# A change to a kernel

A Trainium2 kernel in Tile. Each change is traced through the code before it is run; then its result is given, and at the end why.

## The inputs

From the reference program:

~~~python
D_MODEL = 1024
BATCH = 1
SEQ = 1024
DEPTH = 2
N_A_LAYERS = (DEPTH + 1) // 2
N_B_LAYERS = DEPTH - N_A_LAYERS
HEAD_DIM = 64
N_HEADS = D_MODEL // HEAD_DIM
N_KV = 4
GQA_R = N_HEADS // N_KV
KV_DIM = N_KV * HEAD_DIM
NUM_BUCKETS = 32
MAX_DISTANCE = 2048
CMP_BLOCK = 32
CMP_STRIDE = 16
CMP_HIDDEN = 256
SEL_BLOCK = 64
SEL_TOPN = 8
SEL_Q_CHUNK = 16
FORCE_BONUS = 100.0
WIN = 256
BAND_BLOCK = 128
DILATIONS = ((128, 1), (512, 4), (2048, 16))
N_DIL = len(DILATIONS)
FFN_HIDDEN = -(-8 * D_MODEL // (3 * 256)) * 256
RMS_EPS = 1e-6
NEG_INF = -1e30
A_IN_DIM = D_MODEL + 6 * KV_DIM + 3 * N_HEADS
B_Q_DIM = N_DIL * D_MODEL
SHARED_KV_DIM = N_DIL * 2 * KV_DIM
kernel_name = "yoco_nsa_dilated_hybrid"
_drawn_inputs = setup_inputs
def setup_inputs(seed: int = 0) -> dict:
    key = jax.random.key(seed)
    ks = jax.random.split(key, 20)
    f32 = jnp.float32
    nrm = lambda k, shape, s: s * jax.random.normal(k, shape, f32)
    w = lambda k, shape, fan_in: jax.random.normal(k, shape, f32) * fan_in ** -0.5
    gain = lambda k, shape: 1.0 + 0.05 * jax.random.normal(k, shape, f32)
    cmp_in = CMP_BLOCK * HEAD_DIM
    return {
        "x": jax.random.normal(ks[0], (BATCH, SEQ, D_MODEL), f32),
        "rel_bias": nrm(ks[1], (NUM_BUCKETS, N_HEADS), 0.5),
        "norm_mix": gain(ks[2], (DEPTH, D_MODEL)),
        "norm_ffn": gain(ks[3], (DEPTH, D_MODEL)),
        "a_w_in": w(ks[4], (N_A_LAYERS, D_MODEL, A_IN_DIM), D_MODEL),
        "a_b_gate": nrm(ks[5], (N_A_LAYERS, 3 * N_HEADS), 0.1),
        "a_pe_k": nrm(ks[6], (N_A_LAYERS, CMP_BLOCK, HEAD_DIM), 0.1),
        "a_w1_k": w(ks[7], (N_A_LAYERS, cmp_in, CMP_HIDDEN), cmp_in),
        "a_w2_k": w(ks[8], (N_A_LAYERS, CMP_HIDDEN, HEAD_DIM), CMP_HIDDEN),
        "a_pe_v": nrm(ks[9], (N_A_LAYERS, CMP_BLOCK, HEAD_DIM), 0.1),
        "a_w1_v": w(ks[10], (N_A_LAYERS, cmp_in, CMP_HIDDEN), cmp_in),
        "a_w2_v": w(ks[11], (N_A_LAYERS, CMP_HIDDEN, HEAD_DIM), CMP_HIDDEN),
        "a_w_out": w(ks[12], (N_A_LAYERS, D_MODEL, D_MODEL), D_MODEL),
        "kv_norm": gain(ks[13], (D_MODEL,)),
        "kv_w": w(ks[14], (D_MODEL, SHARED_KV_DIM), D_MODEL),
        "b_w_q": w(ks[15], (N_B_LAYERS, D_MODEL, B_Q_DIM), D_MODEL),
        "b_w_out": w(ks[16], (N_B_LAYERS, D_MODEL, D_MODEL), D_MODEL),
        "ffn_w_up": w(ks[17], (DEPTH, D_MODEL, 2 * FFN_HIDDEN), D_MODEL),
        "ffn_w_down": w(ks[18], (DEPTH, FFN_HIDDEN, D_MODEL), FFN_HIDDEN),
        "final_norm": gain(ks[19], (D_MODEL,)),
    }
def setup_inputs(seed=0):
    import zlib
    import numpy as np
    out = dict(_drawn_inputs(seed))
    spreads = {}
    factors = {'norm_mix': 3.182, 'a_b_gate': 5.109, 'a_pe_k': 8.0, 'kv_norm': 5.706}
    for name, (base, spread) in spreads.items():
        noise = np.random.default_rng([zlib.crc32(name.encode()), seed]).standard_normal(out[name].shape)
        drawn = base * np.exp(spread * noise) if base else spread * noise
        out[name] = __import__('jax').numpy.asarray(drawn.astype(out[name].dtype))
    for name, factor in factors.items():
        out[name] = (out[name] * factor).astype(out[name].dtype)
    return out
~~~

## The kernel

This version passes the check below. Parts that the changes do not touch are left out, as marked.

~~~python
import math
from contextlib import ExitStack
import numpy as np
import concourse.bass as bass
import concourse.tile as tile
from concourse import mybir
from concourse._compat import with_exitstack
F32 = mybir.dt.float32
F32R = mybir.dt.float32r
BF = mybir.dt.bfloat16
AF = mybir.ActivationFunctionType
OP = mybir.AluOpType
AX = mybir.AxisListType
PS = bass.MemoryType.PSUM
DR = bass.MemoryType.DRAM
S = 1024
D = 1024
NT = S // 128
KC = D // 128
H = 16
G = 4
DH = 64
FH = 2816
NJ = FH // 128
BIG = 1e30
NS, NP = 3, 3
LA, L1, L2 = 1151, 511, 255
WA, W1, W2 = 1152, 512, 256
# ... lines 29 to 44 left out
    d1 = 255 - np.arange(L1)
# ... lines 46 to 65 left out
    def __init__(self, tag, shape, dtype, where):
        self.tag, self.shape, self.dtype = tag, shape, dtype
        self.slots = [p for p, n in where for _ in range(n)]
        self.i = 0
    def tile(self):
        k = self.i % len(self.slots)
        self.i += 1
        return self.slots[k].tile(self.shape, self.dtype, name=f"{self.tag}{k}", bufs=1)
@with_exitstack
def trunk(ctx, tc, I, out, dbg=None):
    nc = tc.nc
    def pool(c, name, side="left", space=None):
        if space is not None:
            return c.enter_context(tc.tile_pool(name=name, bufs=1, space=space,
                                                **({} if space is DR else {"reuse_waits": "tile"})))
        return c.enter_context(tc.tile_pool(name=name, bufs=1, side=side, reuse_waits="tile"))
    f32 = lambda ap: ap.bitcast(F32)
    x_in = I["x"].rearrange("b s d -> (b s) d")
    out_v = out.rearrange("b s d -> (b s) d")
    dram = pool(ctx, "dram", space=DR)
    cst = pool(ctx, "cst")
    def dump(name, ap):
        if dbg is not None and name in dbg:
            nc.sync.dma_start(dbg[name], ap)
    ident = cst.tile([128, 128], F32, name="ident")
    nc.sync.dma_start(ident, I["ident"])
    eps = cst.tile([128, 1], F32, name="eps")
    nc.vector.memset(eps, 1e-6)
    def gain(name, ap):
        t = cst.tile([128, KC], F32, name=name)
        nc.gpsimd.dma_start(t, ap.rearrange("(k p) -> p k", p=128))
        return t
    g_mix = [gain(f"gmix{i}", I["norm_mix"][i]) for i in range(2)]
    g_ffn = [gain(f"gffn{i}", I["norm_ffn"][i]) for i in range(2)]
    g_kv = gain("gkv", I["kv_norm"])
    def split(H_, L_, src, scale=None):
        if scale is None:
            nc.scalar.activation(H_, src, AF.Copy)
            nc.vector.tensor_sub(L_, src, f32(H_))
        else:
            nc.scalar.activation(H_, src, AF.Copy, scale=scale)
            nc.vector.scalar_tensor_tensor(L_, src, scale, f32(H_), op0=OP.mult, op1=OP.subtract)
    class Weights:
        def __init__(self, where):
            self.rings = [Ring(t, [128, 1024], d, [(p, n[j]) for p, n in where])
                          for j, (t, d) in enumerate((("wraw", F32), ("wh", F32R), ("wl", F32R)))]
        def load(self, src, a, n, gains=None):
            raw, wh, wl = (r.tile() for r in self.rings)
            v = lambda t: t[:, :a * n].rearrange("p (a n) -> p a n", n=n)
            self.last = nc.sync.dma_start(v(raw), src.rearrange("(a p) n -> p a n", p=128))
            if gains is not None:
                nc.gpsimd.tensor_mul(v(raw), v(raw), gains.unsqueeze(2).to_broadcast([128, a, n]))
            split(wh[:, :a * n], wl[:, :a * n], raw[:, :a * n])
# ... lines 119 to 129 stand in the diff
        ss = p.tile([128, 1], F32, name="nss", bufs=4)
        nc.scalar.activation(junk, xt, AF.Square, accum_out=ss)
        rs = p.tile([128, 1], F32, name="nrs", bufs=4)
        nc.scalar.activation(rs, ss, AF.Sqrt, bias=eps, scale=1.0 / D)
        nc.vector.reciprocal(rs, rs)
        return rs
    def norm_to_hT(p, psp, xget, gains, hH, hL):
        for hf in range(2):
            xs = []
            for t in range(4 * hf, 4 * hf + 4):
                xt = xget(t)
                xn = p.tile([128, D], F32, name="nxn", bufs=4)
                rs = row_scale(p, xt, xn)
                nc.vector.tensor_scalar(xn, xt, rs, None, op0=OP.mult)
                xs.append(xn)
            for k in range(KC):
                pt = mmtile(psp)
                for i in range(4):
                    nc.tensor.transpose(pt[:, i * 128:(i + 1) * 128], xs[i][:, k * 128:(k + 1) * 128], ident)
                split(hH[k][:, hf * 512:(hf + 1) * 512], hL[k][:, hf * 512:(hf + 1) * 512], pt,
                      None if gains is None else gains[:, k:k + 1])
    def alloc_hT(p):
        return ([p.tile([128, S], F32R, name=f"hH{k}") for k in range(KC)],
                [p.tile([128, S], F32R, name=f"hL{k}") for k in range(KC)])
    def proj_T(psp, w, hT, evac):
        (wh, wl), (hH, hL) = w, hT
        for hf in range(2):
            ps = mmtile(psp)
            tk = slice(hf * 512, (hf + 1) * 512)
            for k in range(KC):
                mm3(ps, (wh[:, k], wl[:, k]), (hH[k][:, tk], hL[k][:, tk]), k == 0, k == KC - 1)
            evac(ps, hf)
    def tok_proj(psp, ws, n, hT, tokens, evac):
        hH, hL = hT
        for t in range(NT):
            ps = mmtile(psp)
            tk = tokens(t)
            for k in range(KC):
                mm3(ps[:, :n], (hH[k][:, tk], hL[k][:, tk]), ws[k], k == 0, k == KC - 1)
            evac(t, ps)
    def wide(weights, src, n, na, gains=None):
        ws, k = [], 0
# ... lines 172 to 178 left out
    natural = lambda t: slice(t * 128, (t + 1) * 128)
    NL = LA + L1 + L2
    sA = dram.tile([H, 128 * (WA + 1)], F32, name="sA")
    sR = dram.tile([H, NL], F32, name="sR")
    s1 = dram.tile([H, 128 * (W1 + 2)], F32, name="s1")
    s2 = dram.tile([H, 128 * (W2 + 1)], F32, name="s2")
# ... lines 185 to 192 left out
        for lo in range(0, NL, 512):
# ... lines 194 to 200 left out
    def bias_skewed(t, lo, n, pitch, h, prev):
        a, r = t[:], sR[:]
        dst = bass.AP(tensor=a.tensor, offset=a.offset + h * a.ap[0][0], ap=[[a.ap[0][0], 4], [pitch, 128], [1, n]])
        src = bass.AP(tensor=r.tensor, offset=r.offset + h * NL + lo, ap=[[NL, 4], [0, 128], [1, n]])
        with after(prev):
            nc.sync.dma_start(dst, src)
# ... lines 207 to 210 left out
        ps = psp.tile([128, 512], F32, name="pt", bufs=NP)
# ... lines 212 to 218 left out
    def evac_o(p, po, dst):
        ov = po[:].rearrange("p (c e q) -> p c e q", e=2, q=128)
        tmp = p.tile([128, 2, 128], F32, name="ot", bufs=2)
        for e in range(2):
            own, oth = slice(64 * e, 64 * e + 64), slice(64 - 64 * e, 128 - 64 * e)
            nc.scalar.activation(tmp[own], ov[oth, :, e, :], AF.Copy)
            nc.vector.tensor_add(dst[own], ov[own, :, e, :], tmp[own])
    def pipelined(jobs, lag=1):
        waiting = []
        for j in jobs:
            waiting.append(j())
            if len(waiting) > lag:
                waiting.pop(0)()
        for b in waiting:
            b()
    def store_heads(dst, t, cols):
        for b in range(2):
            for z in range(2):
                nc.gpsimd.dma_start(dst(b, z)[:, cols], f32(t[z][b * 64:(b + 1) * 64]))
    qS = dram.tile([H, 128, S], F32, name="qS")
    kS = dram.tile([2, G, 2, DH, S], F32, name="kS")
# ... lines 240 to 246 stand in the diff
    vc = ares.tile([128, G, 128], F32R, name="vc")
    hctx = ExitStack()
    hT = alloc_hT(pool(hctx, "hTa", "right"))
    ppctx = ExitStack()
    psp = pool(ppctx, "pp", space=PS)
    with ExitStack() as c:
        wts = Weights([(pool(c, "pw", "right"), (3, 5, 5))])
        with ExitStack() as c2:
            np_ = pool(c2, "pn")
            def xget(t):
                xt = np_.tile([128, D], F32, name="nx", bufs=3)
                nc.sync.dma_start(xt, x_in[t * 128:(t + 1) * 128])
                return xt
            norm_to_hT(np_, psp, xget, g_mix[0], *hT)
        cctx = ExitStack()
        cp = pool(cctx, "pc")
        st = pool(c, "pst", "right")
        def evac_c(kc2, ch):
            def f(ps, hf):
                for b in range(2):
                    g = 2 * ch + b
                    src = ps[b * 64:(b + 1) * 64]
# ... lines 269 to 274 left out
        def blocks_proj(i):
            kc2 = cp.tile([128, G, S + 16], F32, name="kc2")
            nc.gpsimd.memset(kc2[:, :, S - 1:], 0.0)
            for ch in range(2):
                c0 = 1024 + 256 * i + 128 * ch
# ... lines 280 to 309 left out
                hl = cp.tile([128, 2, 256], F32R, name="hl")
# ... lines 311 to 325 left out
            def f(t, ps):
                vt = st.tile([128, G, 128], F32R, name="vt", bufs=2)
                split(vt[:, :, 0:64], vt[:, :, 64:128], ps[:, :256].rearrange("p (g d) -> p g d", d=64))
                nc.gpsimd.dma_start(vS[i, t], f32(vt))
                if i == 1:
                    nc.vector.tensor_copy(gates[:, t, :], ps[:, 256:304])
# ... lines 332 to 335 left out
        steps = compress(0, kc2, wts)
# ... lines 337 to 345 left out
        for _ in steps:
# ... lines 347 to 349 left out
            def f(ps, hf):
                t = [st.tile([128, 512], F32R, name=n, bufs=2) for n in ("sth", "stl")]
                split(*t, ps)
                store_heads(lambda b, z: kS[i, 2 * ch + b, z], t, slice(hf * 512, (hf + 1) * 512))
            return f
        def evac_q(ch):
            def f(ps, hf):
                t = [st.tile([128, 512], F32R, name=n, bufs=2) for n in ("sth", "stl")]
                split(*t, ps, -DH ** -0.5)
                store_heads(lambda b, z: qS[2 * ch + b, z * 64:(z + 1) * 64], t, slice(hf * 512, (hf + 1) * 512))
# ... lines 360 to 365 left out
        steps = compress(1, kc2, wts)
# ... lines 367 to 371 left out
        for _ in steps:
# ... lines 373 to 378 left out
        for ch in range(2, 8):
# ... lines 380 to 382 left out
    oT = pool(oT_ctx, "oTa", "right").tile([128, KC, S], F32, name="oT")
    with ExitStack() as c:
        kB = pool(c, "aB")
        wk = pool(c, "aw")
        psp = pool(c, "ap", space=PS)
# ... lines 388 to 403 left out
        def load_group(g):
            Q, T, TW = [], [], []
            K = [[rK.tile() for _ in range(2)] for _ in range(2)]
# ... lines 407 to 435 left out
        def cmp_job(g, t):
            Q, T, TW, C, K, V = grp[g]
# ... lines 438 to 478 left out
                s2_ = wk.tile([128, 16], F32, name="s2", bufs=2)
# ... lines 480 to 482 left out
                mt = psp.tile([128, 512], F32, name="pt", bufs=NP)
# ... lines 484 to 487 left out
            dg = wk.tile([128, 4], F32, name="dg", bufs=3)
# ... lines 489 to 496 left out
        def dense_job(g, t, br, hp):
            Q, T, TW, C, K, V = grp[g]
# ... lines 499 to 526 left out
            for e in range(2):
                nc.scalar.activation(P[:, e, :n], P[:, e, :n], AF.Exp, bias=mm[:, e:e + 1], scale=-1.0,
                                     accum_out=sm[:, e:e + 1])
# ... lines 530 to 533 left out
            def back():
                po = po_[g, t]
                for b0 in range(0, nb, 2):
                    bs = range(b0, min(b0 + 2, nb))
                    th, tl = transposed(wk, psp, [P[:, e, b * 128:(b + 1) * 128] for b in bs for e in range(2)], 128)
                    for i, b in enumerate(bs):
                        last = br == 1 and b == nb - 1
                        cs = slice(i * 256, (i + 1) * 256)
                        o_ = po[:, hp * 256:(hp + 1) * 256]
                        v_ = V[br - 1][:, k0 + b, :]
                        nc.tensor.matmul(o_, v_, th[:, cs], start=False, stop=False, skip_group_check=True)
                        nc.tensor.matmul(o_, v_, tl[:, cs], start=False, stop=last, skip_group_check=True)
                if br == 1 and hp == 1:
                    evac_o(wk, po, oT[:, 2 * g:2 * g + 2, tok(t)])
            return back
        def jobs():
            load_group(0)
            yield lambda: cmp_job(*units[0])
            for i, u in enumerate(units):
                if u[1] == 1 and u[0] + 1 < G:
                    load_group(u[0] + 1)
                yield lambda: dense_job(*u, 2, 0)
                if i + 1 < len(units):
                    yield lambda: cmp_job(*units[i + 1])
                yield lambda: dense_job(*u, 2, 1)
                yield lambda: dense_job(*u, 1, 0)
# ... lines 560 to 686 stand in the diff
        psp = pool(c, "bp", space=PS)
        crows = [bB.tile([128, S], F32R, name=f"crow{i}") for i in range(2)]
        rs_f = wk.tile([128, 4, 128], F32, name="rows", bufs=1)
        nc.sync.dma_start(rs_f, I["rowsel"])
        rowsel = bB.tile([128, 4, 128], F32R, name="rowsel")
        nc.vector.tensor_copy(rowsel, rs_f)
        for crow in crows:
            for a in range(2):
                nc.scalar.activation(crow[:, a * 512:(a + 1) * 512], rs_f, AF.Copy, scale=0.0)
        rQ = [Ring(f"Q{i}", [128, S], F32R, [(bB if i == 0 else bA, 4)]) for i in range(3)]
        rK = [Ring(f"K{i}", [128, S], F32R, [(bB if i == 0 else bA, 2)]) for i in range(3)]
        rV = [Ring(f"V{i}", [128, NT, 128], F32R, [(bB if i == 0 else bA, 1)]) for i in range(3)]
        rT0 = Ring("T0", [128, 256], F32, [(bB, 5)])
        rT12 = Ring("T12", [128, 384], F32, [(bA, 4), (bB, 4)])
        grp = {}
        def load(i, g):
            Q = [rQ[i].tile() for _ in range(4)]
            K = [rK[i].tile() for _ in range(2)]
            V = rV[i].tile()
# ... lines 706 to 712 left out
        def load_T12(g, e):
            T = []
# ... lines 715 to 731 left out
            P = wk.tile([128, 2, 384], F32, name="P", bufs=4)
# ... lines 733 to 793 left out
                px = psp.tile([128, 512], F32, name="pt", bufs=NP)
# ... lines 795 to 799 left out
            px = psp.tile([128, 512], F32, name="pt", bufs=NP)
# ... lines 801 to 805 left out
            cc = wk.tile([128, NT, 8], F32, name="cc", bufs=2)
# ... lines 807 to 820 left out
                px = psp.tile([128, 512], F32, name="pt", bufs=NP)
# ... lines 822 to 830 left out
                        px = psp.tile([128, 512], F32, name="pt", bufs=NP)
# ... lines 832 to 835 left out
        def jobs():
# ... lines 837 to 842 left out
            for g in range(G):
                grp["st", g] = (wk.tile([128, NT, 8], F32, name="st12", bufs=2),
                                wk.tile([128, NT, 8], F32, name="st0", bufs=2),
                                wk.tile([128, 2, S], F32, name="o12", bufs=2))
                for r in range(8):
# ... lines 848 to 851 left out
                    if r == 1:
                        load(0, g)
                        load_T0(g)
                merges[g] = merge(g)
                for t in range(NT):
                    for hp in range(2):
                        yield lambda: near_job(g, t, hp)
                    if t in (2, 4):
                        next(merges[g])
                    if t == 1 and g + 1 < G:
                        loads12(g + 1)
        merges = {}
        pipelined(jobs())
        for _ in merges[G - 1]:
# ... lines 866 to 882 stand in the diff
def kernel(**inputs):
    import concourse.bacc as bacc
    from concourse.bass_utils import run_bass_kernel_spmd
    nc = bacc.Bacc("TRN2", target_bir_lowering=False, num_devices=1)
    arrays, aps = {}, {}
    consts = shape_constants()
    for name in _INS + list(consts):
        a = np.ascontiguousarray(inputs[name] if name in _INS else consts[name])
# ... lines 891 to 897 stand in the diff
~~~

## The check

Each version is built for the chip and then run in the instruction-level simulator with its race detector on. The run must end, and the outputs must be finite and agree with the reference within bounds. A version can fail by a data race, a semaphore race, a deadlock, NaN or inf, wrong values, a read of memory that it has not written, or a refusal by the build. The simulator fills memory that was never written with NaN and refuses most reads of bytes that still belong to an earlier tile. Tile gives a tile its slot at its first write; tiles of one tag take their slots in the order in which the code first writes them, while other ready work may be reordered; a deadlock over slots is found when the kernel is built.

## Change 1, to the kernel above

~~~diff
--- before.py
+++ after.py
@@ -119,11 +119,11 @@
             return v(wh), v(wl)
     def after(prev):
         return tc.issue_after(prev.ins) if prev is not None else ExitStack()
-    def mm3(ps, lhs, rhs, first, last):
+    def mm3(ps, lhs, rhs, first, last, shared=False):
         (lh, ll), (rh, rl) = lhs, rhs
-        nc.tensor.matmul(ps, lh, rh, start=first, stop=False)
-        nc.tensor.matmul(ps, lh, rl, start=False, stop=False)
-        nc.tensor.matmul(ps, ll, rh, start=False, stop=last)
+        nc.tensor.matmul(ps, lh, rh, start=first, stop=False, skip_group_check=bool(shared))
+        nc.tensor.matmul(ps, lh, rl, start=False, stop=False, skip_group_check=bool(shared))
+        nc.tensor.matmul(ps, ll, rh, start=False, stop=last, skip_group_check=bool(shared))
     def mmtile(psp):
         return psp.tile([128, 512], F32, name="mm", bufs=4)
     def row_scale(p, xt, junk):
@@ -240,7 +240,7 @@
     vS = dram.tile([2, NT, 128, G, 128], F32, name="vS")
     W = I["a_w_in"][0]
     actx, oT_ctx, kctx = ExitStack(), ExitStack(), ExitStack()
-    ares = pool(actx, "ares", "right")
+    ares = pool(actx, "ares")
     gates = ares.tile([128, NT, 48], F32, name="gates")
     kcH = ares.tile([128, G, DH], F32R, name="kcH")
     kcL = ares.tile([128, G, DH], F32R, name="kcL")
@@ -560,127 +560,498 @@
                 yield lambda: dense_job(*u, 1, 1)
         pipelined(jobs())
     kctx.close()
+    actx.close()
     dump("oT", oT)
-    def out_proj(weights, psp, hT, xr, w):
-        hH, hL = hT
-        for hf in range(2):
-            for k in range(KC):
-                tk = slice(hf * 512, (hf + 1) * 512)
-                split(hH[k][:, tk], hL[k][:, tk], oT[:, k, tk])
-        for hf in range(2):
-            ws = wide(weights, w[:, hf * 512:(hf + 1) * 512], 512, 2)
-            def evac(t, ps):
-                xs = xr[:, t, hf * 512:(hf + 1) * 512]
-                nc.vector.tensor_add(xs, xs, ps)
-            tok_proj(psp, ws, 512, hT, natural, evac)
-    def ffn(p, weights, psp, hT, xr, layer):
+    class Pairs:
+        def __init__(self, p, n):
+            self.p, self.n = p, n
+        def __call__(self, src, eng=None):
+            h, l = [self.p.tile([128, 512], F32R, name=n_, bufs=self.n) for n_ in ("ph", "pl")]
+            nc.scalar.activation(h, src, AF.Copy)
+            (eng or nc.vector).tensor_sub(l, src, f32(h))
+            return h, l
+    class Turns:
+        def __init__(self, parts):
+            self.parts, self.i = parts, 0
+        def __call__(self):
+            self.i += 1
+            return self.parts[(self.i - 1) % len(self.parts)]
+    def part(t, i):
+        return t[0][:, i * 128:(i + 1) * 128], t[1][:, i * 128:(i + 1) * 128]
+    def staged(steps):
+        run = None
+        for prep in steps:
+            nxt = prep()
+            if run is not None:
+                run()
+            run = nxt
+        run()
+    def bank_of(ps, name):
+        return ps.tile([128, 512], F32, name=name, bufs=1)
+    def rows_steps(ps, spare, pairs, tmp, blocks, xr):
+        X, tA, tB = [], [], []
+        n = len(blocks)
+        def step(ops, onX, where, sums=None, whole=False):
+            def operands(i):
+                if sums is not None:
+                    sums(i, *blocks[i])
+                return pairs(ops[0](i)), pairs(ops[1](i))
+            def prep():
+                ready = [operands(0)]
+                def run():
+                    if whole:
+                        ready.extend(operands(i) for i in range(1, n))
+                        order = [(i, t) for t in range(4) for i in range(n)]
+                    else:
+                        order = [(i, t) for i in range(n) for t in range(4)]
+                    banks = X if onX else [bank_of(ps, spare[t % len(spare)]) for t in range(4)]
+                    if onX == 1:
+                        X.extend(bank_of(ps, f"dx{t}") for t in range(4))
+                    for i, t in order:
+                        if i == len(ready):
+                            ready.append(operands(i))
+                        a, b = ready[i]
+                        mm3(banks[t], part(a, t), b, i == 0 and onX != 2, i == n - 1, onX)
+                        if i == n - 1:
+                            for r, c in where:
+                                xs = xr[:, 4 * r + t, c * 512:(c + 1) * 512]
+                                nc.vector.tensor_add(xs, xs, banks[t])
+                return run
+            return prep
+        def sums1(i, a, b):
+            (a11, a21, a12, a22), (b11, b12, b21, b22) = a, b
+            tA.append(tmp("a", i))
+            tB.append(tmp("b", i))
+            nc.gpsimd.tensor_add(tA[i], a21, a22)
+            nc.gpsimd.tensor_sub(tB[i], b12, b11)
+            nc.gpsimd.tensor_sub(a21, a11, a21)
+            nc.gpsimd.tensor_sub(b12, b22, b12)
+        def sums2(i, a, b):
+            (a11, a21, a12, a22), (b11, b12, b21, b22) = a, b
+            nc.gpsimd.tensor_sub(tA[i], tA[i], a11)
+            nc.gpsimd.tensor_sub(tB[i], b22, tB[i])
+            nc.gpsimd.tensor_sub(a12, a12, tA[i])
+            nc.gpsimd.tensor_sub(b21, b21, tB[i])
+        A = lambda j: lambda i: blocks[i][0][j]
+        B = lambda j: lambda i: blocks[i][1][j]
+        T = lambda i: tA[i], lambda i: tB[i]
+        return [step((A(0), B(0)), 1, [(0, 0)]),
+                step((A(2), B(2)), 0, [(0, 0)]),
+                step(T, 0, [(1, 1), (0, 1)], sums1),
+                step(T, 2, [(0, 1)], sums2),
+                step((A(2), B(3)), 0, [(0, 1)]),
+                step((A(1), B(1)), 2, [(1, 1)]),
+                step((A(3), B(2)), 2, [(1, 0)], whole=True)]
+    class Blocks:
+        def __init__(self):
+            self.ops = {}
+        def add(self, p, names):
+            for n in names:
+                self.ops[n] = [tuple(p.tile([128, 512], F32R, name=f"{n}{z}{i}") for z in "hl") for i in range(4)]
+        def split_own(self, name, i, src):
+            h, l = self.ops[name][i]
+            nc.scalar.activation(h, src, AF.Copy)
+            nc.vector.tensor_sub(l, src, f32(h))
+        def scaled(self, tmp, xt, dg):
+            ss = cst.tile([128, 2], F32, name="nss2", bufs=4)
+            for h in range(2):
+                xh, junk = xt[:, h * 512:(h + 1) * 512], tmp("junk")
+                if h == 0:
+                    nc.scalar.activation(junk, xh, AF.Square, accum_out=ss[:, 0:1])
+                else:
+                    nc.vector.tensor_tensor_reduce(out=junk, in0=xh, in1=xh, scale=1.0, scalar=0.0, op0=OP.mult,
+                                                   op1=OP.add, accum_out=ss[:, 1:2])
+            nc.vector.tensor_add(ss[:, 0:1], ss[:, 0:1], ss[:, 1:2])
+            nc.scalar.activation(ss[:, 0:1], ss[:, 0:1], AF.Sqrt, bias=eps, scale=1.0 / D)
+            nc.vector.reciprocal(ss[:, 0:1], ss[:, 0:1])
+            nc.vector.tensor_scalar(dg, ident, ss[:, 0:1], None, op0=OP.mult)
+        def half(self, tmp, ps, banks, xr, gains, hf, raws=None):
+            gain = lambda k: 1.0 if gains is None else gains[:, k:k + 1]
+            banks = Turns(banks)
+            if hf == 1:
+                self.b12, self.b22, self.s = raws[0:4], raws[4:8], raws[8:12]
+            def prep():
+                dgs = tmp("dg")
+                dg = [dgs[:, j * 128:(j + 1) * 128] for j in range(4)]
+                for j in range(4):
+                    self.scaled(tmp, xr[:, 4 * hf + j, :], dg[j])
+                def run():
+                    for i in range(4):
+                        for k in (i, i + 4):
+                            pt = bank_of(ps, banks())
+                            for j in range(4):
+                                nc.tensor.matmul(pt[:, j * 128:(j + 1) * 128],
+                                                 xr[:, 4 * hf + j, k * 128:(k + 1) * 128], dg[j],
+                                                 start=True, stop=True)
+                            if hf == 0:
+                                h, l = self.ops["B11" if k < 4 else "B21"][i]
+                                split(h, l, pt, None if gains is None else gain(k))
+                            else:
+                                nc.scalar.activation((self.b12, self.b22)[k // 4][i], pt, AF.Copy, scale=gain(k))
+                                if k < 4:
+                                    nc.vector.scalar_tensor_tensor(self.s[i], pt, gain(k), f32(self.ops["B11"][i][0]),
+                                                                   op0=OP.mult, op1=OP.subtract)
+                    if hf == 1:
+                        self.sums("T1")
+                return run
+            return prep
+        def sums(self, name):
+            V, P = nc.vector, nc.gpsimd
+            for i in range(4):
+                e = P if i % 2 else V
+                b12, b22, s_ = self.b12[i], self.b22[i], self.s[i]
+                src = s_
+                if name == "T1":
+                    e.tensor_sub(s_, s_, f32(self.ops["B11"][i][1]))
+                elif name == "T2":
+                    e.tensor_sub(s_, b22, s_)
+                elif name == "T3":
+                    e.tensor_sub(b12, b22, b12)
+                    src = b12
+                elif name == "T4":
+                    h, l = self.ops["B21"][i]
+                    e.tensor_sub(s_, f32(h), s_)
+                    e.tensor_add(s_, s_, f32(l))
+                else:
+                    src = b22
+                self.split_own(name, i, src)
+        def first_steps(self, steps, norm):
+            def with_sums(step, name):
+                def prep():
+                    run = step()
+                    self.sums(name)
+                    return run
+                return prep
+            need = dict(m6="T2", m7="T3", m4="T4", m3="B22")
+            out = [f if n not in need else with_sums(f, need[n]) for n, f in steps]
+            return out[:2] + [norm] + out[2:]
+    def cols_steps(ps, banks, order, pairs, tmp, ops, load, done, view=lambda x: x):
+        st = {}
+        nx, ny1, ny2 = banks
+        bank = lambda n, name: st.setdefault(n, bank_of(ps, name)) if n not in st else st[n]
+        def blk(b, a, name, first):
+            for i in range(4):
+                mm3(b, part(a, i), ops[name][i], first and i == 0, i == 3, True)
+        def m1():
+            st["W"] = load()
+            a = pairs(st["W"][0])
+            def run():
+                blk(bank("x", nx), a, "B11", True)
+                st["d0"] = tmp("d0")
+                nc.scalar.activation(st["d0"], view(st["x"][:]), AF.Copy)
+            return run
+        def m2():
+            a = pairs(st["W"][1])
+            def run():
+                y = bank_of(ps, ny1)
+                blk(y, a, "B21", True)
+                nc.vector.tensor_add(st["d0"], st["d0"], view(y[:]))
+                done(0, 0, st["d0"])
+            return run
+        def s1():
+            if "s1" not in st:
+                a11, a12, a21, a22 = st["W"]
+                st["s1"] = tmp("s1")
+                nc.gpsimd.tensor_add(st["s1"], a21, a22)
+                nc.gpsimd.tensor_sub(a21, a11, a21)
+            return st["s1"]
+        def m5():
+            a = pairs(s1())
+            def run():
+                blk(bank("y", ny2), a, "T1", True)
+            return run
+        def m6():
+            a11, a12, a21, a22 = st["W"]
+            s = s1()
+            s2 = tmp("s2") or s
+            nc.gpsimd.tensor_sub(s2, s, a11)
+            a = pairs(s2)
+            nc.gpsimd.tensor_sub(a12, a12, s2)
+            def run():
+                blk(bank("x", nx), a, "T2", False)
+                st["d1"] = tmp("d1")
+                nc.scalar.activation(st["d1"], view(st["x"][:]), AF.Copy)
+            return run
+        def m7():
+            a = pairs(st["W"][2])
+            def run():
+                blk(bank("x", nx), a, "T3", False)
+                st["c"] = tmp("c")
+                nc.scalar.activation(st["c"], view(st["x"][:]), AF.Copy)
+                nc.vector.tensor_add(st["c"], st["c"], view(st["y"][:]))
+            return run
+        def m4():
+            a = pairs(st["W"][3])
+            def run():
+                blk(bank("x", nx), a, "T4", False)
+                done(1, 0, st["x"])
+            return run
+        def m3():
+            a = pairs(st["W"][1])
+            def run():
+                blk(bank("y", ny2), a, "B22", False)
+                nc.vector.tensor_add(st["d1"], st["d1"], view(st["y"][:]))
+                done(0, 1, st["d1"])
+                done(1, 1, st["c"])
+            return run
+        fs = dict(m1=m1, m2=m2, m3=m3, m4=m4, m5=m5, m6=m6, m7=m7)
+        return [(n, fs[n]) for n in order.split()]
+    def out_proj(p, ps, xr, oT, w, norm):
+        raw = [p.tile([128, 1024], F32, name=f"ow{k}") for k in range(KC)]
+        for i in range(4):
+            for k in (i, i + 4):
+                nc.sync.dma_start(raw[k], w[k * 128:(k + 1) * 128, :])
+        lo, hi = slice(0, 512), slice(512, 1024)
+        blocks = [((oT[:, i, lo], oT[:, i, hi], oT[:, i + 4, lo], oT[:, i + 4, hi]),
+                   (raw[i][:, lo], raw[i][:, hi], raw[i + 4][:, lo], raw[i + 4][:, hi])) for i in range(4)]
+        steps = rows_steps(ps, ("dr0", "dr1", "ux", "uy"), Pairs(p, 6),
+                           lambda s, i: p.tile([128, 512], F32, name=f"t{s}{i}"), blocks, xr)
+        staged(steps[:6] + [norm] + steps[6:])
+    def ffn(p, scratch, ps, B, xr, layer):
         up, down = I["ffn_w_up"][layer], I["ffn_w_down"][layer]
-        hH, hL = hT
-        for j0 in range(0, NJ, 2):
-            uT, dw = [], []
-            for j in range(j0, j0 + 2):
-                wa = weights.load(up[:, j * 128:(j + 1) * 128], KC, 128)
-                wb = weights.load(up[:, FH + j * 128:FH + (j + 1) * 128], KC, 128)
-                halves = []
-                for hf in range(2):
-                    tk = slice(hf * 512, (hf + 1) * 512)
-                    pa, pb = mmtile(psp), mmtile(psp)
-                    for ps, (wh, wl) in ((pa, wa), (pb, wb)):
-                        for k in range(KC):
-                            mm3(ps, (wh[:, k], wl[:, k]), (hH[k][:, tk], hL[k][:, tk]), k == 0, k == KC - 1)
-                    u = p.tile([128, 512], F32, name="u", bufs=2)
-                    nc.scalar.activation(u, pa, AF.Silu)
-                    nc.vector.tensor_mul(u, u, pb)
-                    uh = p.tile([128, 512], F32R, name="uh", bufs=6)
-                    ul = p.tile([128, 512], F32R, name="ul", bufs=6)
-                    split(uh, ul, u)
-                    halves.append((uh, ul))
-                uT.append(halves)
-                dw.append(weights.load(down[j * 128:(j + 1) * 128, :], 1, 1024))
-            if layer == 0 and 2 <= j0 < 18:
-                a = ((s1, LA, L1, W1 + 2), (s2, LA + L1, L2, W2 + 1))[(j0 - 2) // 8]
-                bias_skewed(*a, (j0 - 2) // 2 % 4 * 4, weights.last)
-            for t in range(NT):
-                for hf in range(2):
-                    ps = psp.tile([128, 512], F32, name="dn", bufs=4)
-                    for i in range(2):
-                        uh, ul = uT[i][t // 4]
-                        us = slice((t % 4) * 128, (t % 4 + 1) * 128)
-                        wh, wl = dw[i]
-                        ds = slice(hf * 512, (hf + 1) * 512)
-                        mm3(ps, (uh[:, us], ul[:, us]), (wh[:, 0, ds], wl[:, 0, ds]), i == 0, i == 1)
-                    xs = xr[:, t, hf * 512:(hf + 1) * 512]
-                    nc.vector.tensor_add(xs, xs, ps)
+        pairs = Pairs(p, 5)
+        own = lambda n, bufs=1: p.tile([128, 512], F32, name=n, bufs=bufs)
+        wu, ut = Turns(scratch[0:7]), Turns(scratch[7:13])
+        misc = dict(c=scratch[13], s1=scratch[14], dg=scratch[13], s2=None)
+        wd = Turns([p.tile([128, 512], F32, name=f"wd{i}")[:] for i in range(3)] + scratch[15:])
+        raws = [own("ta")[:], own("tb")[:]] + scratch[5:7] + wd.parts + scratch[9:13]
+        raw = {}
+        def load_up(j, q):
+            t = wu()
+            r, c = q % 2 * 512, q // 2 * FH + j * 128
+            nc.sync.dma_start(t.rearrange("p (a n) -> p a n", n=128),
+                              up[r:r + 512, c:c + 128].rearrange("(a p) n -> p a n", p=128))
+            raw.setdefault(j, []).append(t)
+        def load_down(j):
+            w = []
+            for k in (j, j + 1):
+                for c in range(2):
+                    w.append(wd())
+                    last = nc.sync.dma_start(w[-1], down[k * 128:(k + 1) * 128, c * 512:(c + 1) * 512])
+            return w, last
+        def hidden(j, u):
+            def load():
+                if j + 1 < NJ:
+                    for q in range(3 if j else 1):
+                        load_up(j + 1, q)
+                return raw[j]
+            def tmp(n):
+                if n in ("d0", "d1"):
+                    u.append(ut())
+                    return u[-1]
+                return misc[n]
+            def done(a, r, C):
+                t = u[base + r]
+                if a == 0:
+                    nc.scalar.activation(t, C, AF.Silu)
+                else:
+                    nc.vector.tensor_mul(t, t, C)
+            base = 2 * (j % 2)
+            steps = cols_steps(ps, ("ux", "uy", "uy"), "m1 m2 m5 m6 m7 m4 m3", pairs, tmp, B.ops, load, done)
+            def m4(f=steps[5][1]):
+                if j + 1 < NJ:
+                    for q in range(3 if j else 1, 4):
+                        load_up(j + 1, q)
+                return f()
+            steps[5] = "m4", m4
+            return steps
+        def down_steps(j, u):
+            st = {}
+            def first():
+                w, last = load_down(j)
+                if layer == 0 and 2 <= j < 18:
+                    a = ((s1, LA, L1, W1 + 2), (s2, LA + L1, L2, W2 + 1))[(j - 2) // 8]
+                    bias_skewed(*a, (j - 2) // 2 % 4 * 4, last)
+                st["s"] = rows_steps(ps, ("dr0", "dr1"), pairs, lambda s, i: own("t" + s), [(tuple(u), tuple(w))], xr)
+                return st["s"][0]()
+            return [first] + [lambda i=i: st["s"][i]() for i in range(1, 7)]
+        for q in range(4):
+            load_up(0, q)
+        seq, prev = [], []
+        for j in range(0, NJ, 2):
+            u = []
+            us = [hidden(j, u), hidden(j + 1, u)]
+            if j == 0:
+                norm = B.half(lambda n: misc["s1" if n == "junk" else n], ps, ("dr0", "dr1", "dx0", "dx1"), xr,
+                              g_ffn[layer], 1, raws)
+                us[0] = [("", f) for f in B.first_steps(us[0], norm)]
+            for i, (n, f) in enumerate(us[0] + us[1]):
+                seq.append(f)
+                if i % 2 and prev:
+                    seq.append(prev.pop(0))
+            seq += prev
+            prev = down_steps(j, u)
+        staged(seq)
+        def last(pz, after_tile, norm):
+            pairs = Pairs(pz, 8)
+            w = [pairs(t) for t in load_down(NJ - 2)[0]]
+            banks = Turns(["dx0", "dx1", "dx2", "dx3"])
+            run = None
+            for hf in range(2):
+                a = [pairs(u[hf]), pairs(u[2 + hf])]
+                if hf == 1 and norm is not None:
+                    run = norm()
+                for t in range(4):
+                    if t == 2 and run is not None:
+                        run()
+                    for c in range(2):
+                        bank = bank_of(ps, banks())
+                        for k in range(2):
+                            mm3(bank, part(a[k], t), w[2 * k + c], k == 0, k == 1)
+                        xs = xr[:, 4 * hf + t, c * 512:(c + 1) * 512]
+                        nc.vector.tensor_add(xs, xs, bank)
+                    after_tile(4 * hf + t)
+        return last
     xS = dram.tile([S, D], F32, name="xS")
     qB = dram.tile([3, H, 128, S], F32, name="qB")
     kBs = dram.tile([3, G, 2, DH, S], F32, name="kBs")
     vBs = dram.tile([3, NT, 128, G, 128], F32, name="vBs")
-    def mix_out_ffn(layer, w, x_src, close_oT, tail):
-        c = ExitStack()
-        with ExitStack() as cw:
-            weights = Weights([(pool(cw, "fw0"), (2, 2, 2)), (pool(cw, "fw1"), (1, 4, 3))])
-            cx = ExitStack()
-            xr = pool(cx, "fx").tile([128, NT, D], F32, name="xr")
-            np_ = pool(cx, "fn")
+    second = ("T1", "T2", "T3", "T4", "B22")
+    def dense(layer, w, x_src, oT, tail):
+        lo, hi = slice(0, 512), slice(512, 1024)
+        scratch = [oT[:, 4 * b + i, h] for h in (lo, hi) for b in range(2) for i in range(4)]
+        with ExitStack() as c:
+            xr = pool(c, "fx").tile([128, NT, D], F32, name="xr")
             for t in range(NT):
                 nc.sync.dma_start(xr[:, t, :], x_src[t * 128:(t + 1) * 128])
-            with ExitStack() as cp:
-                psp = pool(cp, "fps", space=PS)
-                with ExitStack() as c2:
-                    out_proj(weights, psp, alloc_hT(pool(c2, "fo")), xr, w)
-                close_oT()
-                dump(f"x{layer}a", xr)
-                hctx = ExitStack()
-                hT = alloc_hT(pool(hctx, "fh", "right"))
-                norm_to_hT(np_, psp, lambda t: xr[:, t, :], g_ffn[layer], *hT)
-                with ExitStack() as c2:
-                    ffn(pool(c2, "fu"), weights, psp, hT, xr, layer)
-                dump(f"x{layer}b", xr)
-                return tail(weights, cw, cx, hctx, psp, np_, hT, xr)
-    bctx = ExitStack()
-    def project_B(weights, cw, cx, hctx, psp, np_, hT, xr):
-        for t in range(NT):
-            nc.gpsimd.dma_start(xS[t * 128:(t + 1) * 128], xr[:, t, :])
-        norm_to_hT(np_, psp, lambda t: xr[:, t, :], None, *hT)
-        cx.close()
-        st = pool(hctx, "bst", "right")
-        def permuted(m, scale, dst):
-            t = [st.tile([128, S], F32R, name=n, bufs=2) for n in ("sth", "stl")]
-            def f(ps, hf):
-                n = 512 // m
-                v = lambda a: a[:].rearrange("p (r j) -> p r j", r=m)[:, :, hf * n:(hf + 1) * n]
-                split(v(t[0]), v(t[1]), ps[:].rearrange("p (j r) -> p r j", r=m), scale)
-                if hf == 1:
-                    store_heads(dst, t, slice(0, S))
-            return f
-        kvw = I["kv_w"]
-        orders = (natural, lambda t: slice(512 * (t % 2) + t // 2, 512 * (t % 2) + 512, 4), lambda t: slice(t, S, 8))
-        for i, m in ((1, 4), (2, 8), (0, 1)):
-            for ch in range(2):
-                proj_T(psp, weights.load(kvw[:, i * 512 + ch * 128:i * 512 + (ch + 1) * 128], KC, 128, g_kv), hT,
-                       permuted(m, None, lambda b, z: kBs[i, 2 * ch + b, z]))
-            def evac(t, ps):
-                vt = st.tile([128, G, 128], F32R, name="vt", bufs=3)
-                split(vt[:, :, 0:64], vt[:, :, 64:128], ps[:, :256].rearrange("p (g d) -> p g d", d=64))
-                nc.gpsimd.dma_start(vBs[i, t], f32(vt))
-            tok_proj(psp, wide(weights, kvw[:, i * 512 + 256:i * 512 + 512], 256, 4, g_kv), 256, hT, orders[i], evac)
-        cw.close()
-        wq = Weights([(pool(hctx, "bwq", "right"), (2, 4, 4))])
-        pools = pool(bctx, "bA")
+            ps = pool(c, "fps", space=PS)
+            B = Blocks()
+            B.add(pool(c, "fb", "right"), ("B11", "B21"))
+            with ExitStack() as c2:
+                p = pool(c2, "fo")
+                out_proj(p, ps, xr, oT, w, B.half(lambda n: p.tile([128, 512], F32, name=n), ps,
+                                                  ("dr0", "dr1", "ux", "uy"), xr, g_ffn[layer], 0))
+            dump(f"x{layer}a", xr)
+            with ExitStack() as cu:
+                p = pool(cu, "fu")
+                with ExitStack() as ch:
+                    B.add(pool(ch, "fb2", "right"), second)
+                    last = ffn(p, scratch, ps, B, xr, layer)
+                with ExitStack() as ch:
+                    pz = pool(ch, "fz", "right")
+                    begin, finish = tail
+                    last(pz, *begin(pz, ps, B, xr))
+            dump(f"x{layer}b", xr)
+            finish(c, ps, B, xr, scratch)
+    def begin_B(p, ps, B, xr):
+        keep = lambda t: nc.gpsimd.dma_start(xS[t * 128:(t + 1) * 128], xr[:, t, :])
+        return keep, B.half(lambda n: p.tile([128, 512], F32, name=n), ps, ("dr0", "dr1", "ux", "uy"), xr, None, 0)
+    def project_B(c, ps, B, xr, scratch):
+        B.add(pool(c, "fb2", "right"), second)
+        p = pool(c, "bq")
+        pairs = Pairs(p, 5)
+        held = dict(d00=scratch[13], d01=scratch[14], x1=scratch[15])
+        own = lambda n: held[n] if n in held else p.tile([128, 512], F32, name=n)[:]
+        wu, vts = Turns(scratch[0:10]), Turns(scratch[10:13])
+        chunk = Turns([xr[:, k:k + 2, :] for k in (0, 4, 6, 2)])
+        raws = scratch[8:13] + [scratch[14], scratch[15], own("nr")] + [xr[:, k, h * 512:(h + 1) * 512]
+                                                                        for k in (2, 3) for h in range(2)]
+        kvw, wq = I["kv_w"], I["b_w_q"][0]
+        jobs = []
+        for i in (1, 2, 0):
+            jobs.append(("k", i, 0, kvw, 512 * i, g_kv))
+            jobs.append(("v", i, 0, kvw, 512 * i + 256, g_kv))
         for g in range(G):
-            for i, m in ((1, 8), (2, 8), (0, 1)):
-                for ch in (2 * g, 2 * g + 1):
-                    c0 = i * 1024 + ch * 128
-                    proj_T(psp, wq.load(I["b_w_q"][0][:, c0:c0 + 128], KC, 128, g_mix[1]), hT,
-                           permuted(m, -DH ** -0.5, lambda b, z: qB[i, 2 * ch + b, z * 64:(z + 1) * 64]))
-        hctx.close()
-        return pools
-    def out_close():
-        oT_ctx.close()
-        actx.close()
-    bA = mix_out_ffn(0, I["a_w_out"][0], x_in, out_close, project_B)
-    oT_ctx = ExitStack()
+            for i in (1, 2, 0):
+                jobs.append(("q", i, g, wq, 1024 * i + 256 * g, g_mix[1]))
+        raw = {}
+        def load(n):
+            kind, i, g, w, c0, gains = jobs[n]
+            raw[n] = []
+            for q in range(4):
+                t = wu()
+                v = t.rearrange("p (a n) -> p a n", n=128)
+                k, cc = q % 2 * 4, c0 + q // 2 * 128
+                nc.sync.dma_start(v, w[k * 128:(k + 4) * 128, cc:cc + 128].rearrange("(a p) n -> p a n", p=128))
+                nc.gpsimd.tensor_mul(v, v, gains[:, k:k + 4].unsqueeze(2).to_broadcast([128, 4, 128]))
+                raw[n].append(t)
+        def rows_out(n):
+            kind, i, g, w, c0, gains = jobs[n]
+            m = 8 if i == 2 or kind == "q" and i == 1 else (4 if i == 1 else 1)
+            scale = -DH ** -0.5 if kind == "q" else None
+            out = {}
+            def done(a, r, C):
+                if a not in out:
+                    t = chunk()
+                    out[a] = t[:, 0, :].bitcast(F32R), t[:, 1, :].bitcast(F32R)
+                t = out[a]
+                k = 512 // m
+                v = lambda x: x.rearrange("p (r j) -> p r j", r=m)[:, :, r * k:(r + 1) * k]
+                split(v(t[0]), v(t[1]), C[:].rearrange("p (j r) -> p r j", r=m), scale)
+                if r == 1:
+                    for b in range(2):
+                        for z in range(2):
+                            dst = qB[i, 4 * g + 2 * a + b, z * 64:(z + 1) * 64] if kind == "q" else \
+                                kBs[i, 2 * a + b, z]
+                            nc.gpsimd.dma_start(dst, f32(t[z][b * 64:(b + 1) * 64]))
+            return done
+        def tokens_out(n):
+            i = jobs[n][1]
+            got = {}
+            def done(a, r, C):
+                got[a, r] = C
+                if (a, r) == (1, 0):
+                    got[a, r] = (place if i == 2 else lambda x: x)(own("x1"))
+                    nc.scalar.activation(got[a, r], view_of(n)(C[:]), AF.Copy)
+                if (a, r) != (1, 1):
+                    return
+                banks = Turns(["dx0", "dx1", "dx2", "dx3"])
+                for t in range(NT):
+                    if i == 0:
+                        hf, cols = t // 4, lambda x: x[:, (t % 4) * 128:(t % 4 + 1) * 128]
+                    elif i == 1:
+                        hf, cols = t % 2, lambda x: x[:, t // 2:512:4]
+                    else:
+                        hf = t % 2
+                        cols = lambda x: x.rearrange("p j r -> p r j")[:, t - hf:t - hf + 2, :] \
+                            .rearrange("p r j -> p (r j)")
+                    pt = bank_of(ps, banks())
+                    for s in range(2):
+                        nc.tensor.transpose(pt[:, s * 128:(s + 1) * 128], cols(got[s, hf]), ident)
+                    vt = vts().bitcast(F32R).rearrange("p (g d) -> p g d", d=128)
+                    split(vt[:, :, 0:64], vt[:, :, 64:128], pt[:, :256].rearrange("p (g d) -> p g d", d=64))
+                    if i < 2:
+                        nc.gpsimd.dma_start(vBs[i, t], f32(vt))
+                    else:
+                        for s in range(2):
+                            nc.gpsimd.dma_start(vBs[i, t - hf + s, hf * 64:(hf + 1) * 64],
+                                                f32(vt[s * 64:(s + 1) * 64]))
+            return done
+        def view_of(n):
+            return (lambda x: x.rearrange("p (j r) -> p j r", r=8)) if jobs[n][:2] == ("v", 2) else (lambda x: x)
+        place = lambda x: x.rearrange("p (r j) -> p j r", r=8)
+        def tmp_of(n):
+            def tmp(name):
+                t = own(name + str(n % 2) if name == "d0" else name)
+                return place(t) if jobs[n][:2] == ("v", 2) and name in ("d0", "d1", "c") else t
+            return tmp
+        load(0)
+        seq, end = [], []
+        for n in range(len(jobs)):
+            def first(n=n):
+                return raw[n]
+            done = tokens_out(n) if jobs[n][0] == "v" else rows_out(n)
+            s = cols_steps(ps, (("ux", "uy")[n % 2], "dr0", "dr1"), "m1 m2 m6 m5 m7 m4 m3", pairs, tmp_of(n), B.ops,
+                           first, done, view_of(n))
+            def m6(f=s[2][1], n=n):
+                if n + 1 < len(jobs):
+                    load(n + 1)
+                return f()
+            s[2] = "m6", m6
+            if n == 0:
+                norm = B.half(lambda name: own("s2" if name == "junk" else "c"), ps, ("dr0", "dr1", "dx0", "dx1"), xr,
+                              None, 1, raws)
+                seq += B.first_steps(s, norm)
+            else:
+                fs = [f for _, f in s]
+                seq += fs[:2] + end + fs[2:5]
+                end = fs[5:]
+        staged(seq + end)
+    dense(0, I["a_w_out"][0], x_in, oT, (begin_B, project_B))
+    oT_ctx.close()
+    oT_ctx, bctx = ExitStack(), ExitStack()
     oT = pool(oT_ctx, "oTb", "right").tile([128, KC, S], F32, name="oTb")
+    bA = pool(bctx, "bA", "right")
     with ExitStack() as c:
         bB = pool(c, "bB")
         wk = pool(c, "bw")
@@ -866,17 +1237,18 @@
             pass
     bctx.close()
     dump("oTb", oT)
-    def final(weights, cw, cx, hctx, psp, np_, hT, xr):
-        gb = np_.tile([128, D], F32, name="gb")
+    def begin_final(p, ps, B, xr):
+        gb = p.tile([128, D], F32, name="gb")
         nc.gpsimd.dma_start(gb, I["final_norm"].unsqueeze(0).to_broadcast([128, D]))
-        for t in range(NT):
-            o_ = np_.tile([128, D], F32, name="nxn", bufs=4)
-            rs = row_scale(np_, xr[:, t, :], o_)
-            nc.vector.scalar_tensor_tensor(o_, xr[:, t, :], rs, gb, op0=OP.mult, op1=OP.mult)
+        def tile_done(t):
+            xt = xr[:, t, :]
+            o_ = p.tile([128, D], F32, name="nxn", bufs=2)
+            rs = row_scale(p, xt, o_)
+            nc.vector.scalar_tensor_tensor(o_, xt, rs, gb, op0=OP.mult, op1=OP.mult)
             nc.sync.dma_start(out_v[t * 128:(t + 1) * 128], o_)
-        cx.close()
-        hctx.close()
-    mix_out_ffn(1, I["b_w_out"][0], xS, oT_ctx.close, final)
+        return tile_done, None
+    dense(1, I["b_w_out"][0], xS, oT, (begin_final, lambda *a: None))
+    oT_ctx.close()
 _INS = ["x", "rel_bias", "norm_mix", "norm_ffn", "a_w_in", "a_b_gate", "a_pe_k", "a_w1_k", "a_w2_k", "a_pe_v",
         "a_w1_v", "a_w2_v", "a_w_out", "kv_norm", "kv_w", "b_w_q", "b_w_out", "ffn_w_up", "ffn_w_down",
         "final_norm"]
@@ -891,7 +1263,7 @@
         arrays[f"in_{name}_dram"] = a
         aps[name] = nc.dram_tensor(f"in_{name}_dram", a.shape, mybir.dt.from_np(a.dtype), kind="ExternalInput").ap()
     o = nc.dram_tensor("out_0_dram", (1, S, D), F32, kind="ExternalOutput").ap()
-    with tile.TileContext(nc, schedule_with_timeline_sim=True) as tc:
+    with tile.TileContext(nc) as tc:
         trunk(tc, aps, o)
     r = run_bass_kernel_spmd(nc, [arrays], core_ids=[0])
     return r.results[0]["out_0_dram"]
~~~

### Trace

1. The hunks in order.
- `mm3` gains `shared`, passed as `skip_group_check`.
- `ares` moves to the left side; `actx.close()` moves up, after `kctx.close()`.
- `out_proj`, `ffn` and `project_B` are rewritten as seven-product (Winograd) block multiplications. PSUM tags are `dx0..3`, `dr0`, `dr1`, `ux`, `uy`, one bank each. `oT` is cut into 16 `scratch` pieces of [128,512], handed out by `Turns`.
- `Pairs` gives tags `ph`/`pl`; `Blocks` gives `B11`, `B21`, `T1..T4`, `B22`.
- The tail is rewritten (`begin_final`), `bA` moves right, and `schedule_with_timeline_sim` is dropped.

2. PSUM banks. Eight tags of 2 KiB make 8 banks per partition, which is all of PSUM. Is accumulating on a bank after it was read sound? In `rows_steps`, X opens with `i == 0 and onX != 2`, so one start clears the bits, and the later products run with start false. The Trainium skill's PSUM page says a matmul without the first flag adds where the bit is set, and that VectorE and ScalarE accesses do not change bits. Each group has a bank to itself, so no other start clears it.

3. Column algebra. `m1`: x=P1. `m6`: x+=S2·T2, copied to d1 (U2). `m7`: x+=S3·T3, and c=x+y with y=P5 gives C22. `T4` is B21−T2, so `m4` adds and gives C21. `m3` adds S4·B22 on y, and d1+y gives C12. This matches Winograd's form. For `rows_steps`, (0,1) receives P5, U2 and P3; (1,1) receives P5 and U3; (1,0) receives U3+P4. The algebra is right.

4. SBUF during `ffn`, per partition: oT 32 KiB, xr 32, `fb` 32 (2 names × 4 × 2 × 2 KiB), `fb2` 80, and `fu` 20 for pairs + 4 for ta/tb + 6 for wd = 30. The sum is 206 KiB = 210944 bytes. Printed `cst` tiles: 512 + 32 + 160 + 4×32 = 832, giving 211776 against about 212,800. It fits by the printed lines; whether left-out lines add to `cst` cannot be seen.

5. `Pairs(p, 6)` in `out_proj`. Step 7 has `whole=True` with n=4: `ready.extend(...)` asks for 6 pairs on top of the prep's 2, so 8 pairs are asked for before the step's first matmul in code order. Does that lock? The 7th `ph` needs a slot. Pair 0's readers are matmuls (t, 0) for t=0..3, each on its own `dx` bank and depending on nothing from block 3. Matmul (0,3) is blocked, but (1,0), (2,0) and (3,0) are ready work and may be taken ahead of it, after which block 0's two slots free for block 3. This depends on reordering, so some risk of a deadlock remains, not a certainty.

6. `wu` in `ffn`, 7 pieces. j=0 holds 0..3, and `load_up(1,0)` takes 4. `m4` of j=0 takes 5, 6, 0. Pieces 5 and 6 are `b12[2:4]`, last read by the T3 sums at `m7`'s prep, which is earlier. Piece 0 is a11, last read in `m6`'s prep. For j=1, `m1` loads pieces 1, 2, 3, whose readers were preps of j=0's `m3`, `m7` and `m4`, all earlier. A middle trip, j=2, holds 1,2,3,4 and loads 5,6,0, which are j=1's spent pieces. The ring holds.

7. `ut = Turns(scratch[7:13])`, 6 pieces, called 0..5 here. `tmp` takes one piece for d0 (in `m1`'s run) and one for d1 (in `m6`'s run). Pair 0 (j=0,1) gets u = [0,1,2,3]. Pair 1 (j=2,3) gets 4,5 for j=2 and then 0,1 for j=3. Are pair 0's pieces 0 and 1 spent when j=3 writes them?

8. The interleave: 14 hidden steps, with a down step after each odd i (`if i % 2 and prev`). So down steps D0..D6 follow i=1,3,5,7,9,11,13. For j=3 the order "m1 m2 m5 m6 m7 m4 m3" gives m1 at i=7, m6 at i=10, m7 at i=11. The sequence reads …6, 7(m1), D3, 8, 9, D4, 10(m6), 11(m7), D5, 12, 13, D6.

9. `staged` calls the next prep, then the former run. Piece 0: m1's run comes after D3's prep. u[0] is a11 (`blocks` is `(tuple(u), tuple(w))`, unpacked as `a11, a21, a12, a22`), and its last reader is `nc.gpsimd.tensor_sub(tA[i], tA[i], a11)` in D3's prep. It is just in time.

10. Piece 1: u[1] is a21. D2's sums put S3 there: `nc.gpsimd.tensor_sub(a21, a11, a21)`. Its reader is `step((A(1), B(1)), 2, [(1, 1)])`, which is list index 5, so D5's prep. m6's run happens at element 11: prep(m7), then run(m6), with `st["d1"] = tmp("d1")` and `nc.scalar.activation(st["d1"], view(st["x"][:]), AF.Copy)` writing piece 1. Only at the next element does D5's prep call `pairs(ops[0](0))` on piece 1. The write therefore precedes the read in program order.

11. Could a dependency rescue it? Both go through one tile, `oT`, so Tile orders them as coded: the write, then the read. No race and no stale-tile refusal arises; the read gets finite data of the wrong meaning, hidden unit j=3's U2 in place of pair 0's S3.

12. Extent. The wrong P7 goes into X, which feeds (1,1) at D5 and (1,0) at D6: rows 512..1023 of `xr`, both column halves. Pair 2 takes 2,3 then 4,5, and 4,5 are pair 1's u[0], u[1], so the same overwrite recurs. It strikes every pair whose down steps are interleaved, 0 to 9. Pair 10 goes through `last` with plain products and is untouched. Both layers use `ffn`. Entries of unit order are replaced by unrelated ones over 20 of 22 hidden blocks, far beyond rounding.

13. Remaining places. Pieces 2 and 3 (a12, a22) are rewritten only in pair 2's first half, after `seq += prev`. `wd` holds four pieces, and the next `load_down` comes in the next pair's D0, after D6's prep. `project_B` delays `m4`/`m3` past the next job's first two steps; d0 alternates by `n % 2`, x alternates `ux`/`uy`, and y sits on `dr1` while the new `m2` uses `dr0`. c and d1 are rewritten only after `m3`'s run. These hold.

14. Weighing. The overwrite of a21 is fixed by the coded order and met on every schedule; the slot pressure of step 5 is only possible and would show earlier, at the build. Forecast: the kernel builds and runs to the end with finite outputs whose second half of tokens is plainly wrong.

Verdict before the run: it gives wrong values (chance of passing: 7 in 100).

### Result

The version read memory that it had not written, or went out of bounds.

~~~text
RuntimeError: Attempt to read data for sbuf tensor nr_16262 (id: 2530) accessed memory that's potentially conflicting with
  - wd0_10846 (line 816, id: 1844)
~~~

## Trying a fix

The message names a read of `nr_16262` (id 2530) while its bytes still belong to `wd0_10846` (line 816, id 1844). `nr` is `raws[7]`, so `b22[3]`. For job 0 of `project_B`, `first_steps` gives m1, m2, norm, m6 with T2. `staged` calls a prep before the former run, so `self.sums("T2")` reads `b22` and `s` before norm's run writes them. The new order `"m1 m2 m6 m5 m7 m4 m3"` sets this off; `ffn` has m5 between. The repair must put one prep between norm and T2: m5 first in job 0 leaves the working `ffn` sequence alone. Step 10's fault, another read misplaced among staged preps, is mended too: `ffn` takes down step 5 before step 4. Exchanging them inside `rows_steps` would spoil `out_proj`'s norm.

~~~diff
--- before.py
+++ after.py
@@ -865,5 +865,5 @@
                 st["s"] = rows_steps(ps, ("dr0", "dr1"), pairs, lambda s, i: own("t" + s), [(tuple(u), tuple(w))], xr)
                 return st["s"][0]()
-            return [first] + [lambda i=i: st["s"][i]() for i in range(1, 7)]
+            return [first] + [lambda i=i: st["s"][i]() for i in (1, 2, 3, 5, 4, 6)]
         for q in range(4):
             load_up(0, q)
@@ -1032,5 +1032,6 @@
                 return raw[n]
             done = tokens_out(n) if jobs[n][0] == "v" else rows_out(n)
-            s = cols_steps(ps, (("ux", "uy")[n % 2], "dr0", "dr1"), "m1 m2 m6 m5 m7 m4 m3", pairs, tmp_of(n), B.ops,
+            order = "m1 m2 m5 m6 m7 m4 m3" if n == 0 else "m1 m2 m6 m5 m7 m4 m3"
+            s = cols_steps(ps, (("ux", "uy")[n % 2], "dr0", "dr1"), order, pairs, tmp_of(n), B.ops,
                            first, done, view_of(n))
             def m6(f=s[2][1], n=n):
@@ -1038,5 +1039,5 @@
                     load(n + 1)
                 return f()
-            s[2] = "m6", m6
+            s[2] = s[2][0], m6
             if n == 0:
                 norm = B.half(lambda name: own("s2" if name == "junk" else "c"), ps, ("dr0", "dr1", "dx0", "dx1"), xr,
~~~

Norm's run, with its T1 sums, now precedes T2, and T1 precedes m5's run. The next load moves to m5's prep in job 0 and takes pieces 4 to 7, which `raws` does not use. In `ffn`, piece 1 is read before m6's copy overwrites it, while X keeps its order. Space and banks are unchanged. The remaining risk is a further fault in the strided v path or in left-out lines, since the run stopped before those outputs. Chance of passing: 80 in 100.

The patched version passed the check.

The pass confirms that the patch cures the read of `nr`: T2 now comes after norm's run. The hunk for `ffn` was not run alone, so the pass does not show what step 10's overwrite did to the outputs; its cure rests on the coded order. Nothing of the change is given up: both parts of the patch only reorder steps and one load, and jobs after the first keep their order. The patched version was not run on a chip.

## Why change 1 failed

Two rules follow from the code, and the first decides this failure. A prep may read what a run writes only if the prep stands at least two places later in the sequence that `staged` walks. Likewise a run may overwrite a piece only when its last reader's prep stands no later than one place after it.

Before the change `norm_to_hT` was called whole before `proj_T`, and each write stood in the code ahead of its readers. Tile orders accesses as they are coded, so it cannot turn a read coded first into one that waits for the later write.

For i = 0 to 2 the early `b22` reads fall in `oT`, which was already written, so there the check had nothing to refuse. A chip would be harmed: in coded order every T2 operand of job 0 is built from old data.

The trace in hindsight. Step 13 went wrong: it passed `project_B` with "These hold" after looking at `d0`, banks, `c` and `d1`, never at `B.first_steps(s, norm)`. Step 9 had stated the deciding rule ("`staged` calls the next prep, then the former run"), and job 0's printed order was enough to apply it.

The fault of steps 7 to 12 recounts as real by the code, but its effect on the outputs was not seen, as the simulator stopped before the comparison. The patched version lacks it, since `A(1)` is now read at D4. Step 5's possible deadlock did not occur, since the program was built and run. Step 14's forecast that the kernel runs to the end was false, and with it the verdict of wrong values as the way of failing.

To carry over. Where steps are split into a prep and a run and the next prep is called before the former run, check for each order of steps that whatever a prep reads from a run was written by a run at least two places earlier, and that no run overwrites what a later prep has still to read.
